# A change to a kernel

A Trainium2 kernel in Tile. Each change is traced through the code before it is run; then its result is given, and at the end why.

## The inputs

From the reference program:

~~~python
D_MODEL = 2048
BATCH = 1
SEQ = 256
DEPTH = 1
N_MIXERS = 3
N_HEADS = 16
HEAD_DIM = D_MODEL // N_HEADS
D_FF = 4 * D_MODEL
CONV_WIDTH = 31
MOBA_BLOCK = 256
MOBA_TOPK = 3
MOBA_Q_CHUNK = 16
FOX_Q_BLOCK = 128
NORM_EPS = 1e-6
NEG_INF = -1e30
LAYER_MIXERS = tuple(i % N_MIXERS for i in range(DEPTH))
N_CONV = LAYER_MIXERS.count(0)
N_MOBA = LAYER_MIXERS.count(1)
N_FOX = LAYER_MIXERS.count(2)
kernel_name = 'hybrid_conv_moba_fox_decoder'
_drawn_inputs = setup_inputs
def setup_inputs(seed: int = 0) -> dict:
    key = jax.random.key(seed)
    ks = iter(jax.random.split(key, 32))
    d = D_MODEL
    sd = d ** -0.5
    return {
        'x': _normal(next(ks), (BATCH, SEQ, d), 1.0),
        'c': _normal(next(ks), (BATCH, d), 1.0),
        'norm1_g': 1.0 + _normal(next(ks), (DEPTH, d), 0.02),
        'norm2_g': 1.0 + _normal(next(ks), (DEPTH, d), 0.02),
        'mod_w': _normal(next(ks), (DEPTH, d, 6 * d), 0.5 * sd),
        'mod_b': _normal(next(ks), (DEPTH, 6 * d), 0.02),
        'mlp_w1': _normal(next(ks), (DEPTH, d, D_FF), sd),
        'mlp_w2': _normal(next(ks), (DEPTH, D_FF, d), D_FF ** -0.5),
        'conv_w_in': _normal(next(ks), (N_CONV, d, 2 * d), sd),
        'conv_b_in': _normal(next(ks), (N_CONV, 2 * d), 0.02),
        'conv_dw_w': _normal(next(ks), (N_CONV, CONV_WIDTH, d), CONV_WIDTH ** -0.5),
        'conv_dw_b': _normal(next(ks), (N_CONV, d), 0.02),
        'conv_ln_g': 1.0 + _normal(next(ks), (N_CONV, d), 0.02),
        'conv_ln_b': _normal(next(ks), (N_CONV, d), 0.02),
        'conv_w_out': _normal(next(ks), (N_CONV, d, d), sd),
        'conv_b_out': _normal(next(ks), (N_CONV, d), 0.02),
        'moba_w_qkv': _normal(next(ks), (N_MOBA, d, 3 * d), sd),
        'moba_q_g': 1.0 + _normal(next(ks), (N_MOBA, HEAD_DIM), 0.02),
        'moba_k_g': 1.0 + _normal(next(ks), (N_MOBA, HEAD_DIM), 0.02),
        'moba_w_o': _normal(next(ks), (N_MOBA, d, d), sd),
        'fox_w_in': _normal(next(ks), (N_FOX, d, 4 * d + N_HEADS), sd),
        'fox_b_f': 2.0 + _normal(next(ks), (N_FOX, N_HEADS), 0.5),
        'fox_q_g': 1.0 + _normal(next(ks), (N_FOX, HEAD_DIM), 0.02),
        'fox_k_g': 1.0 + _normal(next(ks), (N_FOX, HEAD_DIM), 0.02),
        'fox_w_o': _normal(next(ks), (N_FOX, d, d), sd),
    }
def setup_inputs(seed=0):
    import zlib
    import numpy as np
    out = dict(_drawn_inputs(seed))
    spreads = {}
    factors = {'norm1_g': 4.607,
     'norm2_g': 3.335,
     'conv_b_in': 4.783,
     'conv_ln_g': 4.246,
     'conv_ln_b': 4.767,
     'conv_b_out': 2.942,
     'conv_dw_b': 7.004}
    for name, (base, spread) in spreads.items():
        noise = np.random.default_rng([zlib.crc32(name.encode()), seed]).standard_normal(out[name].shape)
        drawn = base * np.exp(spread * noise) if base else spread * noise
        out[name] = jnp.asarray(drawn.astype(out[name].dtype))
    for name, factor in factors.items():
        out[name] = (out[name] * factor).astype(out[name].dtype)
    return out
~~~

## The kernel

This version passes the check below. Parts that the changes do not touch are left out, as marked.

~~~python
from contextlib import ExitStack
from functools import partial
from itertools import chain
import concourse.bass as bass
import concourse.tile as tile
from concourse import mybir
from concourse._compat import with_exitstack
F32 = mybir.dt.float32
F32R = mybir.dt.float32r
AF = mybir.ActivationFunctionType
ALU = mybir.AluOpType
PSUM = bass.MemoryType.PSUM
P = 128
T = 256
D = 2048
KT = D // P
FF = 4 * D
QUARTERS = FF // D
# ... lines 19 to 46 left out
SHIFT = 2
# ... lines 48 to 58 left out
UNSCALED = 2
K_OUTER = [("out", 0), ("up", 0, 1)]
SIDE = 14
SPLIT_LOADS = [("col", SC1 * KT + KT - 1), ("col", SH1 * KT + KT - 1), ("first", KT - 1)]
POOLED = [("out", i) for i in range(6)] + [("up", 0, 1), ("up", 0, 2)]
IN_PSUM = range(1, 6)
LATE_GATE = {("up", 0): [0, 0, 0, 1, 1, 1, 1, 0], ("down", 0): [1, 0, 0, 0, 0, 1, 1, 0], ("down", 1): [0, 2, 0, 2, 2, 3, 0, 0]}
SEVEN = (1, 2, 3)
SUMS_AT = (2, 1, 3, 4)
# ... lines 68 to 76 stand in the diff
    nc = tc.nc
    const = ctx.enter_context(tc.tile_pool(name="const", bufs=1))
    wts = ctx.enter_context(tc.tile_pool(name="wts", bufs=1))
    acts = ctx.enter_context(tc.tile_pool(name="acts", bufs=1))
    scratch = ctx.enter_context(tc.tile_pool(name="scratch", bufs=1, space=bass.MemoryType.DRAM))
    tmp = ctx.enter_context(tc.tile_pool(name="tmp", bufs=2))
    ps = ctx.enter_context(tc.tile_pool(name="ps", bufs=2, space=PSUM))
    v = const.tile([P, NVEC], F32, name="v")
    cond = const.tile([P, KT, P], F32, name="cond")
# ... lines 86 to 90 left out
        at = VEC[name] + j
# ... lines 92 to 111 left out
    for i in range(2):
        p = ps.tile([P, 2, 2 * T], F32, name="mm", bufs=2)
# ... lines 114 to 117 left out
    cb = cond.rearrange("p k n -> p (k n)")
    nc.scalar.activation(cz[:, :, 3], col("c", 0, KT), AF.Silu)
    state = {"used": 0}
    modc = const.tile([P, 6 * KT], F32, name="modc")
    for w in (SC1, G1, SC2, G2):
        nc.vector.tensor_scalar(col("modb", w * KT, KT), col("modb", w * KT, KT), 1.0, None, op0=ALU.add)
# ... lines 124 to 131 left out
    HALF = KT // 2
# ... lines 133 to 139 left out
    def source(key):
        kind = key[0]
        if kind == "mod":
            return mod_r[ROWS.index(key[1]), key[2]]
        if kind == "tile":
            return mod_t[TILES.index(key[1])]
        if kind == "col":
            return mod_c[COLS.index(key[1])]
        if kind == "first":
            return w_first[key[1]]
        if kind == "in":
            return w_in[key[1] + key[2] * KT]
        if kind == "out":
            return w_out[2 * key[1] + key[2]]
        if kind == "up":
            return w1[key[1], key[2], key[3]]
        if kind == "down":
            return w2[key[1], key[2], key[3]]
        if kind == "seven":
            return w1[key[1], PLAIN[key[2]], key[3]]
        if kind == "x":
# ... lines 161 to 164 left out
    def top_up():
        while todo and waiting[home(todo[0])] < room[home(todo[0])]:
            key = todo.pop(0)
# ... lines 168 to 171 left out
            elif tag == "first":
                raw[key] = start_pool.tile([P, 2 * HELD, P], F32, name="first", bufs=FIRST)
            elif tag == "x":
# ... lines 175 to 179 left out
            with tc.issue_after(state["load"].ins) if "load" in state else ExitStack():
# ... lines 181 to 186 left out
    def take(key, hold=False):
# ... lines 188 to 191 left out
        return raw.pop(key)
# ... lines 193 to 195 left out
    def split_w(key, engine, w=None):
        w = take(key) if w is None else w
        if key[:2] == ("up", 0) and key[2] < UNSCALED:
            shown[key] = w
        halves = []
        for h in range(2):
            ks = slice(h * HALF, (h + 1) * HALF)
            hi = wts.tile([P, HALF, P], F32R, name="hi", bufs=6)
            lo = wts.tile([P, HALF, P], F32R, name="lo", bufs=6)
            with tc.issue_after(state["silu"]) if key == ("out", 1, 1) else ExitStack():
                with tc.issue_after(state["part"]) if key[0] == "in" and "part" in state else ExitStack():
                    state["w_hi"] = nc.scalar.activation(hi, w[:, ks, :], AF.Copy).ins
            by = nc.vector if key == ("in", HELD, 0) and h == 0 else engine
            with tc.issue_after(state["e_end"]) if key[0] == "out" and engine is nc.vector else ExitStack():
                with tc.issue_after(state["part_sum"]) if key[0] == "in" and "part_sum" in state else ExitStack():
                    end = by.tensor_tensor(lo, w[:, ks, :], hi.bitcast(F32), op=ALU.subtract)
            if by is nc.gpsimd:
                state["pool"] = end.ins
            else:
                state["w_lo_of"] = state.get("w_lo_of", [end.ins])[-1:] + [end.ins]
                state["w_lo"] = end.ins
            halves.append((hi, lo))
        parts[key] = halves
    def split_act(dst, src, on_act=True):
# ... lines 220 to 223 left out
        state["lo_end"] = nc.vector.tensor_tensor(dst[:, :, T : 2 * T], src, dst[:, :, 0:T].bitcast(F32), op=ALU.subtract).ins
    def mm(p, c, key, acts_of, ks=range(KT), merged=False):
        halves = parts[key]
        for k in ks:
            hi, lo = halves[k // HALF]
            m = acts_of[k // 2][:, k % 2, :]
            if merged:
                out_p, begin, end = p[:, c, 0:T], k == 0, k == KT - 1
                w = hi[:, k % HALF, :]
                nc.tensor.matmul(out_p, w, m[:, 0:T], start=begin, stop=False)
                nc.tensor.matmul(out_p, w, m[:, T : 2 * T], start=False, stop=False)
                state["mm_end"] = nc.tensor.matmul(out_p, lo[:, k % HALF, :], m[:, 0:T], start=False, stop=end)
                continue
            nc.tensor.matmul(p[:, c, :], hi[:, k % HALF, :], m, start=(k == 0), stop=(k == KT - 1))
            state["mm_end"] = nc.tensor.matmul(
                p[:, c, T : 2 * T], lo[:, k % HALF, :], m[:, 0:T], start=False, stop=(k == KT - 1),
                skip_group_check=True,
            )
    def mm_pair(p, job, k2):
        for third in (False, True):
            for j in range(2):
                k = 2 * k2 + j
                m = hl[k2][:, j, :]
                for c in range(2):
                    hi, lo = [w[:, k % HALF, :] for w in parts[job + (c,)][k // HALF]]
                    out_p = p[:, c, 0:T]
                    if third:
                        state["mm_end"] = nc.tensor.matmul(out_p, hi, m[:, T : 2 * T], start=False, stop=k == KT - 1)
                    else:
# ... lines 253 to 267 stand in the diff
            steps = [(k, r) for r in sums for k in range(HALF)]
        for k, (t, cs, p) in steps:
            hi, lo = [w[:, 4 * (k % 2) : 4 * (k % 2) + 4, :].rearrange("p k n -> p (k n)")[:, cs]
# ... lines 271 to 281 stand in the diff
            for task in tasks.pop(state["job"], []):
                task()
    def behind(c):
        return tc.issue_after(state.pop("turn_end")) if c and "turn_end" in state else ExitStack()
    def split_seven(q, m):
        name = {1: "x", 5: "x", 6: "x", 4: "x", 7: "w", 3: "z", 2: "y"}[m]
        if m == 1:
            for n in "xw":
                for c in range(2):
# ... lines 291 to 295 left out
        for c in range(2):
            if m in PLUS:
                with tc.issue_after(state["w_lo_of"][c]):
                    nc.vector.tensor_tensor(chain[name, c], chain[name, c], chain[PLUS[m], c], op=ALU.add)
            if m in (6, 4):
                release()
        for c in range(2):
# ... lines 303 to 306 left out
            if c == 0:
                run_tasks()
    def last_tile(name):
        return ("down", QUARTERS - 1) + TILE_OF[name]
    def split_eight(m):
        name = OPERAND[m]
        for n in {1: "xw", 7: "z", 2: "y"}.get(m, ""):
            chain[n] = take(last_tile(n), True)
        if m in PLUS:
            with tc.issue_after(state["w_lo"]):
# ... lines 317 to 336 stand in the diff
    def four_sums(x0, x1):
        a, b, c, d = [two() for _ in range(4)]
        for dst, src in ((a, x0), (b, x1)):
            nc.vector.tensor_tensor(dst, src[:, :, 0:T].bitcast(F32), src[:, :, T : 2 * T].bitcast(F32), op=ALU.add)
        one, two_ = slice(0, P), slice(P, 2 * P)
        for dst, y0, y1 in (
            (c[:, :, one], a[:, :, two_], b[:, :, two_]), (d[:, :, one], a[:, :, one], c[:, :, one]),
            (c[:, :, two_], a[:, :, two_], a[:, :, one]), (d[:, :, two_], b[:, :, one], d[:, :, one]),
        ):
# ... lines 346 to 376 stand in the diff
                      for w in parts["seven", q, m, k // 4][k // 2 % 2]]
            if m in (1, 2, 4):
                at = k + (HALF if m != 1 else 0)
                t = P if m == 4 else 0
                p_hi, p_lo = [hl[at // 2][:, at % 2, n : n + P] for n in (t, T + t)]
            else:
                s = sums_of[{5: 0, 6: 1, 7: 2, 3: 3}[m]][k // 4].rearrange("p a (b n) -> p (a b) n", b=2)[:, k % 4, :]
                p_hi, p_lo = s[:, 0:P], s[:, P : 2 * P]
            begin, end = k == 0 and m not in (2, 3), k == HALF - 1
            nc.tensor.matmul(p, p_hi, hi, start=begin, stop=False, skip_group_check=True)
            nc.tensor.matmul(p, p_hi, lo, start=False, stop=False, skip_group_check=True)
            nc.tensor.matmul(p, p_lo, hi, start=False, stop=end, skip_group_check=True)
    def make_sums(k2):
        a, b, c, d = four_sums(hl[k2], hl[k2 + 4])
        for ms, src, hi in (((0, 2), c, a), ((1, 3), d, b)):
            nc.scalar.activation(hi.bitcast(F32R), src, AF.Copy)
            nc.vector.tensor_tensor(src.bitcast(F32R), src, hi, op=ALU.subtract)
            for j, m in enumerate(ms):
                for h, part in enumerate((hi, src)):
                    nc.sync.dma_start(kept[m, :, 2 * k2 : 2 * k2 + 2, h, :], part[:, :, P * j : P * j + P])
    def load_sum(m):
        sums_of[m] = []
        for h in range(2):
            s = mp.tile([P, 2, 2 * T], F32R, name="u2", bufs=HALF)
            with tc.issue_after(state["load"].ins) if m in (1, 3) else ExitStack():
# ... lines 402 to 405 left out
    def turn(k2):
        b = two()
        nc.vector.transpose(b.rearrange("p a t -> p (a t)"), pair_of(xs, k2).rearrange("p a t -> p (a t)"))
        nc.sync.dma_start(turned[2 * k2 : 2 * k2 + 2].rearrange("k p t -> p k t"), b)
    def turn_out(flat, t, p):
        b = two().rearrange("p a t -> p (a t)")
# ... lines 412 to 417 left out
    def turn_block(q, n, sums):
        flat = new_flat()
        for t, _, p in sums:
            turn_out(flat, t, p)
        square(q, n, turn_in(flat))
    def turn_in(flat):
        halves = [two() for _ in range(2)]
        for h, s in enumerate(halves):
# ... lines 426 to 430 left out
        return halves
    def square(q, n, halves):
        for h, s in enumerate(halves):
# ... lines 434 to 436 left out
            else:
                nc.vector.scalar_tensor_tensor(s, s, 0.0, s, op0=ALU.max, op1=ALU.mult)
            k2 = 2 * n + h
            u2[k2] = mp.tile([P, 2, 2 * T], F32R, name="u2", bufs=HALF)
            split_act(u2[k2], s)
    def fetch(n):
        pieces = []
        for t in range(2):
            b = two().rearrange("p a t -> p (a t)")
# ... lines 446 to 455 left out
    def mod_chunk(nb, kg, w=None):
# ... lines 457 to 459 left out
        begin, end = b == 0 and kg == 0, nb == ends[group[0]] and kg == 3
        if begin:
            mod_finish()
            row_ps.append(ps.tile([P, 512], F32, name="row", bufs=1))
        for k in range(4):
            state["row_end"] = nc.tensor.matmul(
                row_ps[0][32 * k : 32 * k + 32, :], cz[:, 4 * kg + k, 3 - b : 35 - b], w[:, 4 * k : 4 * k + 4, :],
                start=begin, stop=end,
            )
        if end:
            r = tmp.tile([P, 512], F32, name="rowsb", bufs=1)
            with urgent(), tc.issue_after(state["hi_end"]):
                nc.scalar.activation(r, row_ps.pop(), AF.Copy)
# ... lines 473 to 481 left out
    def shift_row(at, w):
        if at == 0:
            row_ps.append(ps.tile([P, 512], F32, name="row", bufs=1))
# ... lines 485 to 490 left out
    def fold_shift():
        n = 2 * UNSCALED
        r = tmp.tile([P, 512], F32, name="rowsb", bufs=1)
        p = ps.tile([P, 512], F32, name="row", bufs=1)
        with urgent():
            nc.scalar.activation(r[:, 0 : n * P], row_ps.pop()[:, 0 : n * P], AF.Copy)
# ... lines 497 to 499 left out
    def mod_bias(at, n, src):
        cs = slice(at, at + n)
        which, k = divmod(at, KT)
        if which in amps:
            g = col("n1g" if which == SC1 else "n2g", k, n)
            nc.vector.tensor_tensor(src, src, col("modb", at, n), op=ALU.add)
            nc.vector.tensor_tensor(amps[which][:, k : k + n], src, g, op=ALU.mult)
        else:
            return nc.vector.tensor_tensor(modc[:, cs], src, col("modb", at, n), op=ALU.add)
    def mod_finish():
        while pending:
            ats, nj, r = pending.pop(0)
            n = len(ats)
            p = ps.tile([P, 512], F32, name="row", bufs=1)
            with urgent():
# ... lines 515 to 518 left out
                for b, at in enumerate(ats):
                    some = len(TILES) if at == TILES[0] else nj
                    with tc.issue_after(state["lo_end"]) if "lo_end" in state else ExitStack():
                        mod_bias(at, some, p[:, 0 : nj * n].rearrange("p (j n) -> p n j", n=n)[:, b, 0:some])
    def mod_col_halves(at):
# ... lines 524 to 526 left out
        for h in range(2):
            ks = slice(h * HALF, (h + 1) * HALF)
            in_order(lambda: nc.vector.scalar_tensor_tensor(
                w[:, ks, :], w[:, ks, :], 1.0, cond[:, ks, :], op0=ALU.mult, op1=ALU.mult, accum_out=accs[h]
            ))
        in_order(lambda: nc.vector.scalar_tensor_tensor(
            accs[0], accs[0], other, col("modb", at), op0=ALU.add, op1=ALU.add
        ))
        if which in amps:
            in_order(lambda: nc.vector.tensor_tensor(amps[which][:, k : k + 1], accs[0], col("n1g", k), op=ALU.mult))
    def mod_col(at, w=None):
# ... lines 538 to 540 left out
        if which == SC2:
            return nc.vector.scalar_tensor_tensor(w, w, 1.0, cb, op0=ALU.mult, op1=ALU.mult, accum_out=acc)
        if which == SH2 and "cond" in state:
            n = HALF * P
            for half, total in zip(state["cond"], (acc, rest2[:, k : k + 1])):
                nc.vector.scalar_tensor_tensor(w[:, 0:n], w[:, 0:n], 1.0, half, op0=ALU.mult, op1=ALU.mult, accum_out=total)
                w = w[:, n:]
            return None
        with tc.issue_after(state["e_end"]) if "e_end" in state else ExitStack():
            end = nc.vector.scalar_tensor_tensor(w, w, 1.0, cb, op0=ALU.mult, op1=ALU.mult, accum_out=acc)
        if which in amps:
            return nc.vector.scalar_tensor_tensor(
                amps[which][:, k : k + 1], acc, col("modb", at), col("n1g", k), op0=ALU.add, op1=ALU.mult
            )
        return end if which == SH2 else mod_bias(at, 1, acc)
# ... lines 556 to 559 left out
    def mods(keys):
        for key in keys:
            if key[0] == "mod":
                mod_chunk(*key[1:])
            elif key[0] == "tile":
# ... lines 565 to 569 left out
    def column_sum(p, tiles, first=True, last=True):
        for i, s in enumerate(tiles):
            end = nc.tensor.matmul(p, ones, s, start=first and i == 0, stop=last and i == len(tiles) - 1).ins
        return end
    def inverse_root(ms, src, scale, r, then=None):
        w = two()
# ... lines 576 to 581 left out
        nc.vector.scalar_tensor_tensor(ms, src, EPS / scale, q, op0=ALU.add, op1=ALU.mult)
        nc.vector.scalar_tensor_tensor(r, ms, 3.0 / scale, guess, op0=ALU.subtract, op1=ALU.mult)
# ... lines 584 to 586 left out
    def ps_two():
        return ps.tile([P, 2, T], F32, name="acc", bufs=2)
    def two():
        return tmp.tile([P, 2, T], F32, name="two", bufs=6)
# ... lines 591 to 596 left out
    hl = [None] * HALF
    def new_hl(k2):
        hl[k2] = acts.tile([P, 2, 2 * T], F32R, name="hl", bufs=HALF)
        return hl[k2]
    def scaled(k2, r):
        n = two()
        nc.vector.tensor_tensor(n, pair_of(xs, k2), spread(r), op=ALU.mult)
# ... lines 604 to 618 left out
    jobs = [("in", i) for i in range(KT)] + [("out", i) for i in range(HALF)]
    for q in range(QUARTERS):
        if q in SEVEN:
            jobs += [("up", q) + m if isinstance(m, tuple) else ("seven", q, m) for m in SEVEN_JOBS]
        else:
            jobs += [("up", q, i) for i in range(HALF)]
        if q < QUARTERS - 1:
            jobs += [("down", q, i) for i in (0, 2, 1, 3, 4, 5, 6, 7)]
        else:
            jobs += [("eight",) + m if isinstance(m, tuple) else ("down", q, m) for m in LAST_JOBS]
    def by_tokens(job):
        return job[0] == "down" or job[0] == "up" and job[1:] not in ((0, 0), (0, 1))
    quota = {("in", i): n for i, n in enumerate(LATE_IN)}
    quota.update({("out", i): LATE_OUT[i] for i in range(HALF)})
    after = {}
    for job in jobs:
        n = quota.get(job, 0)
        after[job], late = late[:n], late[n:]
# ... lines 637 to 652 left out
    for n, job in enumerate(jobs):
# ... lines 654 to 683 left out
    def evac(p, cs=slice(0, 2), out=None):
# ... lines 685 to 691 left out
    p = ps.tile([P, 512], F32, name="small", bufs=1)
    for k2 in range(HALF):
# ... lines 694 to 705 left out
        p = ps.tile([P, 512], F32, name="row", bufs=1)
# ... lines 707 to 712 left out
    for _ in range(2):
        p = ps.tile([P, 2, 2 * T], F32, name="mm", bufs=2)
        held += [pair(p[:, n, :]) for n in range(2)]
    held += [ps.tile([P, 2, T], F32, name="acc", bufs=2) for _ in range(2)]
    held += [pair(ps.tile([P, 512], F32, name=name, bufs=1)) for name in ("small", "row")]
# ... lines 718 to 729 left out
    def last_half(w, h, engine_end):
        hi, lo = [wts.tile([P, HALF, P], F32R, name=name, bufs=6) for name in ("hi", "lo")]
        with tc.issue_after(engine_end):
            end = nc.scalar.activation(hi, w[:, h * HALF : (h + 1) * HALF, :], AF.Copy).ins
# ... lines 734 to 737 left out
        for h, (hi, lo) in enumerate(halves):
# ... lines 739 to 757 left out
    for k in range(KT):
# ... lines 759 to 762 left out
        if c == 0:
            n = two()
            in_order(lambda: nc.vector.tensor_tensor(n, pair_of(xs, k // 2), spread(r1), op=ALU.mult))
            h2 = two()
# ... lines 767 to 775 left out
        with tc.issue_after(state["hi_end"]) if last else ExitStack():
# ... lines 777 to 779 left out
        state["hi_end"] = nc.scalar.activation(hl[k // 2][:, c, 0:T], h, AF.Copy).ins
# ... lines 781 to 786 left out
    last_mm(hl[HALF - 1][:, 1, :], ((hi_a, lo_a), (hi_b, lo_b)))
# ... lines 788 to 801 left out
    def tap(out, acc, ct, j):
        s, w = tap_of(ct, j)
        if j == 0:
            end = nc.vector.tensor_scalar(out, s, w, col("dwb", ct), op0=ALU.mult, op1=ALU.add)
        elif acc is None and ct < UNSHIFTED:
            end = nc.vector.tensor_scalar(out, s, w, None, op0=ALU.mult)
        elif acc is None:
            end = nc.vector.scalar_tensor_tensor(out, s, w, state["small"][:, T : 2 * T], op0=ALU.mult, op1=ALU.add)
        else:
            end = nc.vector.scalar_tensor_tensor(out, s, w, acc, op0=ALU.mult, op1=ALU.add)
        state["tap"] = end.ins
    def join(out, acc, s):
        nc.vector.tensor_tensor(out, acc, s, op=ALU.add)
    def one_sum(ct):
        acc = ps_two()[:, 0, :]
# ... lines 817 to 819 left out
    def two_sums(ct):
        accs = [ps_two()[:, 0, :] for _ in range(2)]
# ... lines 822 to 828 left out
    def shared_taps(n):
        at, total = POOL_TILE, cv(POOL_TILE)
        slots = [cvs[3][:, m, :] for m in range(4)] + [cv(11)]
        slots += [cp.tile([P, T], F32, name="part", bufs=2) for _ in range(n - len(slots))]
        with urgent(), tc.issue_after(state["sg"].ins), tc.issue_after(state["pool"]):
# ... lines 834 to 839 left out
            for part in slots[:n]:
                state["part_sum"] = nc.gpsimd.tensor_tensor(total, total, part, op=ALU.add).ins
    def stream():
        for pair in PAIRS:
            for _ in zip(*[one_sum(ct) for ct in pair]):
# ... lines 845 to 849 left out
    def advance(n):
        for _ in range(n):
            next(conv_taps, None)
    def find_shift():
        state["small"] = ps.tile([P, 512], F32, name="small", bufs=1)
        p = state["small"][:, 0:T]
        end = column_sum(p, [cv(k) for k in range(SHIFT)])
        state["shift"] = cp.tile([P, T], F32, name="shift", bufs=1)
        for dst in (state["small"][:, T : 2 * T], state["shift"]):
            nc.scalar.activation(dst, p, AF.Copy, scale=-1.0 / (SHIFT * P))
        return end
    def add_shift(tiles, n):
        by = state["small"][:, None, T : 2 * T].to_broadcast([P, n, T])
        return nc.vector.tensor_tensor(tiles, tiles, by, op=ALU.add).ins
    def sum_round(pairs, first=False, last=()):
        for n, tiles in enumerate(zip(*pairs)):
            for m, t in enumerate(tiles):
                g = 2 * n + m
                state["stats_end"] = nc.tensor.matmul(
                    state["small"][32 * g : 32 * g + 32, 0:T], ones[:, 0:32], t, start=first, stop=m in last,
# ... lines 870 to 874 left out
    def fold_stats(sums):
        st = ps.tile([P, 2, 2 * T], F32, name="mm", bufs=2)
        for n in range(2):
            nc.tensor.matmul(st[:, n, 0:T], col("fold", n * P, P), sums, start=True, stop=False)
        return st
    def add_stats(st, pairs, last):
        for n, (d, q) in enumerate(pairs):
# ... lines 882 to 885 left out
    def copy_wide(ct, both=True):
        wides[ct] = cp.tile([P, 4, T + 28], F32, name="wide", bufs=2)
        for q in range(4):
            for g in range(4):
                dst = wides[ct][32 * q : 32 * q + 32, g, :]
                src = u[ct][32 * g : 32 * g + 32, q : q + T + 28]
                if both and g % 2 and g + q > 1:
# ... lines 893 to 896 left out
    def make_diag(ct):
        diags[ct] = cp.tile([P, 32, 32], F32, name="diag", bufs=2)
        at = PE_TILES.index(ct)
        with tc.issue_after(state["pool"]):
            nc.gpsimd.tensor_tensor(
# ... lines 902 to 904 left out
                op=ALU.mult,
            )
    def pe_conv(ct, sq=None):
        wide = wides.pop(ct)
        diag = diags.pop(ct)
        p = ps.tile([P, 2, 2 * T], F32, name="mm", bufs=2)[:, 0, 0:T] if sq is None else ps_two()[:, 0, :]
# ... lines 911 to 916 left out
        with urgent():
            if ct >= 14:
                state["cv_end"] = nc.vector.scalar_tensor_tensor(
                    cv(ct), p, col("dwb", ct), state["shift"], op0=ALU.add, op1=ALU.add
# ... lines 921 to 925 left out
    def gate(i, t2):
        sg = two()[:, 0, :]
        state["sg"] = nc.scalar.activation(sg, t2[:, 1, :], AF.Sigmoid, bias=col("b_in", KT + i))
        u[i] = ubufs[i % len(ubufs)]
        state["gated"] = nc.vector.scalar_tensor_tensor(
            u[i][:, PAD : PAD + T], t2[:, 0, :], col("b_in", i), sg, op0=ALU.add, op1=ALU.mult
        ).ins
        return sg
    def mix(ct):
        with tc.issue_after(find_shift()) if ct == SHIFT_AT else ExitStack():
            pe_conv(ct)
    with urgent():
        split_w(jobs[HELD] + (0,), nc.gpsimd)
# ... lines 939 to 943 left out
        with tc.issue_after(state["sg"].ins):
            split_w(jobs[HELD] + (1,), nc.gpsimd)
# ... lines 946 to 949 left out
    def at_job(at, f, *args):
        tasks.setdefault(at, []).append(partial(f, *args))
    def read_block(at, q, n, flat):
        with tc.issue_after(state["load"].ins) if n > 1 else ExitStack():
            halves = turn_in(flat)
        at_job(at, square, q, n, halves)
    def block_out(at, q, n, sums):
        flat = new_flat()
        for t, _, p in sums:
# ... lines 959 to 961 left out
        else:
            at_job(at + 1, read_block, at + 2, q, n, flat)
    def after_seven(at, q, m):
        if m == 6:
            nc.vector.tensor_tensor(kept_of[1], bank[6], kept_of[1], op=ALU.subtract)
            nc.vector.tensor_tensor(kept_of[7], bank[7], kept_of[1], op=ALU.add)
            nc.vector.tensor_tensor(kept_of[1], bank[3], kept_of[1], op=ALU.add)
            flats = kept_of["flats"] = [new_flat() for _ in range(2)]
            turn_out(flats[1], 0, kept_of[1])
            nc.vector.tensor_tensor(kept_of[5], kept_of[5], kept_of[7], op=ALU.add)
            turn_out(flats[1], 1, kept_of[5])
            at_job(at + 1, read_block, at + 3, q, 0, flats[1])
        if m == 2:
            turn_out(kept_of["flats"][0], 0, bank[2])
        if m == 4:
            nc.vector.tensor_tensor(kept_of[7], bank[4], kept_of[7], op=ALU.subtract)
            turn_out(kept_of["flats"][0], 1, kept_of[7])
            read_block(at + 2, q, 2, kept_of["flats"][0])
    def scale_y(s, at, piece):
        nc.vector.tensor_tensor(s, s, cb[:, at], op=ALU.mult)
        nc.vector.tensor_tensor(s, s, piece, op=ALU.add)
    tasks = {}
    state["job"] = KT + HALF - 2
    chain, sums_of, kept_of, last_sums = {}, {}, {}, {}
    for n, job in enumerate(jobs):
# ... lines 987 to 990 left out
        if n < len(jobs) - 1:
            splits(jobs[n + 1])
        for d, ahead, ms in ((2, ("seven", 1), (0, 2)), (1, ("seven", 7), (3,)), (1, ("up", 2), (1,))):
            if n < len(jobs) - d and jobs[n + d][::2] == ahead and jobs[n + d][1] in SEVEN:
# ... lines 995 to 1002 left out
        kind, i = job[0], job[-1]
        if kind == "seven":
            if i == 1:
                bank = {m: ps.tile([P, 512], F32, name=name, bufs=1) for m, name in ((1, "small"), (5, "row"))}
                bank.update({m: ps_two().rearrange("p a t -> p (a t)") for m in (6, 7)})
                bank.update({2: bank[1], 3: bank[5], 4: bank[7]})
                kept_of.update({1: tmp.tile([P, 512], F32, name="rowsb", bufs=1),
                                5: mp.tile([P, 512], F32, name="q5", bufs=1), 7: pad[:, 0:512]})
            mm_seven(bank[i], job[1], i)
            with urgent():
                if i in (1, 5):
                    nc.scalar.activation(kept_of[i], bank[i], AF.Copy)
            if i in (6, 2, 4):
                at_job(n + 1, after_seven, n + 1, job[1], i)
# ... lines 1017 to 1042 stand in the diff
            mm(p, 0, job + (0,), xa, range(SIDE))
            for at in range(2 * UNSCALED):
                shift_row(at, shown.pop(("up", 0, at // 2, at % 2)))
            fold_shift()
            mm(p, 0, job + (0,), xa, range(SIDE, KT))
            mm(p, 1, job + (1,), xa)
        elif job == ("out", 0):
            for k2 in range(HALF):
                with tc.issue_after(state["row_end"].ins) if k2 == 1 else ExitStack():
                    mm_pair(p, job, k2)
# ... lines 1053 to 1055 left out
        elif job in K_OUTER:
            for k2 in range(HALF):
                for c in range(2):
                    mm(p, c, job + (c,), xa if plain else hl, range(2 * k2, 2 * k2 + 2))
        elif kind == "in":
            rows = [key for key in after[job] if key[0] != "col"] if i < KT - 1 else []
            for c in range(2) if i < KT - 1 else (1, 0):
                for ks in (range(HALF), range(HALF, KT)):
                    with tc.issue_after(state.pop("rows_end")) if "rows_end" in state else ExitStack():
                        mm(p, c, job + (c,), hl, ks, i == KT - 1)
            if not CONV_AT.get(n):
                with tc.issue_after(state["mm_end"].ins):
# ... lines 1068 to 1074 stand in the diff
        with tc.issue_after(state["mm_end"].ins) if kind == "in" else ExitStack():
            mod_finish()
        if n == KT - 3:
            for key in cols_in:
                w = take(key)
                with tc.issue_after(state["tap"]):
                    state["col"] = mod_col(key[1], w).ins
        if n == KT - 2:
            scale_col(scales[0])
# ... lines 1084 to 1086 left out
        if kind == "in":
            with urgent(), tc.issue_after(state["col"]) if n >= KT - 3 else ExitStack():
# ... lines 1089 to 1093 left out
            if n == KT - 4:
                nc.gpsimd.tensor_tensor(cv(POOL_TILE), cv(POOL_TILE), state["shift"], op=ALU.add)
# ... lines 1096 to 1100 left out
            if n == KT - 1:
                state["e_end"] = nc.vector.tensor_tensor(cv(12), cv(12), state["shift"], op=ALU.add).ins
# ... lines 1103 to 1127 left out
            sq15 = two()
# ... lines 1129 to 1134 left out
            sums = two()[:, 0, :]
            with urgent(), tc.issue_after(state["conv_end"].ins):
                sum_round([(cv(k), sq[:, k - 12, :]) for k in (12, 13)], last=(1,))
                sum_round([(cv(14), sq[:, 2, :])], last=(0,))
                nc.scalar.activation(sums, state["small"][:, 0:T], AF.Copy)
# ... lines 1140 to 1144 left out
            with urgent(), tc.issue_after(state["row_end"].ins):
                st = fold_stats(sums)
# ... lines 1147 to 1163 left out
            nc.vector.tensor_tensor(gb, modc[:, G1 * KT : G1 * KT + KT], col("b_out", 0, KT), op=ALU.mult)
            with urgent():
                mu = cvp.tile([P, T], F32, name="mu")
                mu2 = cvp.tile([P, T], F32, name="mu2")
                factor = ps.tile([P, 512], F32, name="small", bufs=1)
# ... lines 1169 to 1171 left out
                nc.vector.scalar_tensor_tensor(ms, st[:, 1, 0:T], 1.0 / D, mu2, op0=ALU.mult, op1=ALU.subtract)
                r = inverse_root(ms, ms, 1.0, factor[:, 0:T], AF.Silu)
            for k2 in range(HALF):
                e = two()
                if k2 == 0:
                    with urgent():
                        nc.gpsimd.tensor_tensor(e, pair_of(cvs, 0), spread(mu), op=ALU.subtract)
                        new_hl(0)
                        f = [ps_two()[:, 0, :] for _ in range(2)]
                        for c in range(2):
                            nc.vector.tensor_tensor(e[:, c, :], e[:, c, :], r, op=ALU.mult)
                        for c in range(2):
                            with tc.issue_after(state["hi_end"]) if c else ExitStack():
                                nc.scalar.activation(f[c], e[:, c, :], AF.Silu, bias=col("lnb", c), scale=col("lng", c))
                            state["hi_end"] = nc.scalar.activation(hl[0][:, c, 0:T], f[c], AF.Copy).ins
                            nc.vector.tensor_tensor(
                                hl[0][:, c, T : 2 * T], f[c], hl[0][:, c, 0:T].bitcast(F32), op=ALU.subtract
                            )
                    continue
                f = ps_two()
                with urgent():
                    nc.gpsimd.tensor_tensor(e, pair_of(cvs, k2), spread(mu), op=ALU.subtract)
                    state["e_end"] = nc.vector.tensor_tensor(e, e, spread(r), op=ALU.mult).ins
# ... lines 1195 to 1207 left out
            mp = ctx.enter_context(tc.tile_pool(name="mlp", bufs=1, side="right"))
            u2 = [None] * HALF
            sums = {}
# ... lines 1211 to 1213 left out
        if kind == "out":
# ... lines 1215 to 1218 left out
            with urgent():
                for c in range(2):
                    k = 2 * i + c
                    with tc.issue_after(state["next_hi"]) if i == HALF - 2 else ExitStack():
                        nc.scalar.activation(t2[:, c, :], t2[:, c, :], AF.Identity, scale=mcol(G1, k), bias=gb[:, k : k + 1])
                nc.vector.tensor_tensor(xp, t2, xp, op=ALU.add)
            ss = two()
            nc.scalar.activation(ss, xp, AF.Square)
            if i == 0:
                nc.gpsimd.tensor_tensor(sqacc, ss[:, 0, :], ss[:, 1, :], op=ALU.add)
            elif i < HALF - 1:
                for c in range(2):
                    nc.gpsimd.tensor_tensor(sqacc, sqacc, ss[:, c, :], op=ALU.add)
            a = two()
# ... lines 1233 to 1237 left out
            xa[i] = mp.tile([P, 2, 2 * T], F32R, name="u2", bufs=HALF)
            split_act(xa[i], a)
            if i == IN_PSUM[0]:
                state["cond"] = []
                for h in range(2):
                    half = ps.tile([P, 2, 2 * T], F32, name="mm", bufs=2).rearrange("p a b -> p (a b)")
                    with tc.issue_after(state["silu"]):
                        nc.scalar.activation(half, cb[:, h * HALF * P : (h + 1) * HALF * P], AF.Copy)
# ... lines 1246 to 1251 left out
            if i == HALF - 1:
                mod_finish()
                cs = slice(SH2 * KT, SH2 * KT + KT)
                nc.vector.tensor_tensor(rest2, rest2, col("modb", SH2 * KT, KT), op=ALU.add)
                nc.vector.tensor_tensor(modc[:, cs], modc[:, cs], rest2, op=ALU.add)
                nc.scalar.activation(shz[:, :, 0], modc[:, SH2 * KT : SH2 * KT + KT], AF.Copy)
                sp = ps.tile([P, 512], F32, name="small", bufs=1)
# ... lines 1259 to 1261 left out
        elif kind == "up":
            if job[1:] == (0, 0):
                for k2 in range(HALF):
                    modulate(k2, scaled(k2, r2), SH2, SC2, ps_two())
            if plain:
                with urgent():
                    t2 = evac(p)
                    a = two()
                    nc.vector.tensor_tensor(t2, t2, spread(r2), op=ALU.mult)
                    for c in range(2):
                        at = 2 * i + c
                        nc.scalar.activation(t2[:, c, :], t2[:, c, :], AF.Relu, bias=shc[:, at : at + 1])
                    nc.vector.tensor_tensor(a, t2, t2, op=ALU.mult)
                u2[i] = mp.tile([P, 2, 2 * T], F32R, name="u2", bufs=HALF)
# ... lines 1276 to 1281 stand in the diff
            mods(after[job])
            if job[1] == 0:
                if i == 0:
                    turned = scratch.tile([KT, P, T], F32, name="turned")
                    y = xs.rearrange("p k t -> p (k t)").rearrange("p (b f) -> p b f", b=2)
                turn(i)
# ... lines 1288 to 1296 stand in the diff
                with tc.issue_after(state["w_lo"]):
                    make_sums(SUMS_AT.index(i))
            if job == ("down", 1, 5):
                gates = scratch.tile([1, D], F32, name="gates")
                with tc.issue_after(state["load"].ins):
                    nc.sync.dma_start(gates[0].rearrange("(k p) -> p k", p=P), modc[:, G2 * KT : G2 * KT + KT])
            if job == ("down", 1, 7):
                with tc.issue_after(state["load"].ins):
                    nc.sync.dma_start(cb, gates.to_broadcast([P, D]))
# ... lines 1306 to 1309 left out
                continue
            for t, cs, p in sums.pop((kind, i // 2)):
                at = slice(512 * (i // 2) + cs.start, 512 * (i // 2) + cs.stop)
                s = y[:, t, at]
                if job[1] == 0:
                    nc.scalar.activation(s, p, AF.Copy)
                elif job[1] < QUARTERS - 1:
                    state["drain"] = nc.vector.tensor_tensor(s, p, s, op=ALU.add).ins
                    if job[1] == 2 and i < HALF - 1:
# ... lines 1319 to 1330 stand in the diff
    import concourse.bacc as bacc
    from concourse.bass_utils import run_bass_kernel_spmd
    def cols(a):
        return np.asarray(a).reshape(-1, P).T
    def blocks(w):
        kk, n = w.shape
        return np.ascontiguousarray(w.reshape(kk // D, KT, P, n // P, P).transpose(3, 0, 2, 1, 4))
    dww = np.asarray(conv_dw_w)[0].reshape(TAPS, KT, P).transpose(2, 1, 0).reshape(P, KT * TAPS)
    taps = np.zeros((32, D), np.float32)
# ... lines 1340 to 1352 left out
    w2 = np.asarray(mlp_w2)[0].reshape(QUARTERS, 2, 2, 4, P, 4, 512).transpose(0, 5, 1, 2, 4, 3, 6)
    w2 = np.ascontiguousarray(w2.reshape(QUARTERS, KT // 2, 2, P, KT, P))
    w1_tiles = blocks(np.asarray(mlp_w1)[0])[0 : KT // 4, 0]
    w1 = np.asarray(mlp_w1)[0].reshape(2, 2, 4, P, QUARTERS, 4, 512).transpose(4, 5, 0, 1, 3, 2, 6)
    w1 = np.ascontiguousarray(w1.reshape(QUARTERS, KT // 2, 2, P, KT, P))
# ... lines 1358 to 1375 left out
    aps = [nc.dram_tensor(n, a.shape, F32, kind="ExternalInput").ap() for n, a in arrays.items()]
    out = nc.dram_tensor("out", (P, 2, D), F32, kind="ExternalOutput").ap()
# ... lines 1378 to 1382 left out
~~~

## The check

Each version is built for the chip and then run in the instruction-level simulator with its race detector on. The run must end, and the outputs must be finite and agree with the reference within bounds. A version can fail by a data race, a semaphore race, a deadlock, NaN or inf, wrong values, a read of memory that it has not written, or a refusal by the build. The simulator fills memory that was never written with NaN and refuses most reads of bytes that still belong to an earlier tile. Tile gives a tile its slot at its first write; tiles of one tag take their slots in the order in which the code first writes them, while other ready work may be reordered; a deadlock over slots is found when the kernel is built.

## Change 1, to the kernel above

~~~diff
--- before.py
+++ after.py
@@ -68,9 +68,9 @@
 SEVEN_JOBS = (1, 5, 7, (2,), 3, (3,), 6, (6,), 2, 4, (7,))
 PLAIN = {"x": 4, "w": 0, "z": 1, "y": 5}
 PLUS = {5: "w", 7: "z", 6: "z", 4: "y"}
-LAST_JOBS = (0, 2, (1,), 4, (5,), (7,), 5, (3,), (6,), 6, (2,), (4,), 7)
-ENDS_HALF = [("down", QUARTERS - 1, i) for i in (0, 2)]
-TILE_OF = {"x": (3, 0), "w": (1, 0), "z": (1, 1), "y": (3, 1)}
+LAST_JOBS = (4, (1,), 6, (5,), (7,), (3,), 5, (6,), (2,), 1, (4,), 3, 7)
+TILE_OF = {"x": (2, 0), "w": (0, 0), "z": (0, 1), "y": (2, 1)}
+MORE = {(0, 0): (1, ALU.add), (0, 1): (5, ALU.add), (1, 1): (7, ALU.subtract)}
 OPERAND = {1: "x", 5: "x", 6: "x", 4: "x", 7: "w", 3: "z", 2: "y"}
 @with_exitstack
 def conv_block(ctx: ExitStack, tc: tile.TileContext, x, vec, dwq, c_row, mod_r, mod_t, mod_c, w_first, w_in, w_out, w1, w2, out):
@@ -253,15 +253,14 @@
                         nc.tensor.matmul(out_p, hi, m[:, 0:T], start=k == 0, stop=False)
                         nc.tensor.matmul(out_p, lo, m[:, 0:T], start=False, stop=False)
     def regions(job):
-        if job[:2] != ("down", QUARTERS - 1) or job[2] < 4:
+        if job[:2] != ("down", QUARTERS - 1):
             p = ps.tile([P, 2, 2 * T], F32, name="mm", bufs=2)
             return [(t, slice(0, 512), p[:, t, :]) for t in range(2)]
+        if job[2] < 4:
+            return [(t, slice(0, 512), bank[m]) for t, m in enumerate(((3, 6), (2, 4))[job[2] // 2])]
         if job[2] == 4:
-            return [(t, slice(0, 512), ps_two().rearrange("p a t -> p (a t)")) for t in range(2)]
-        halves = [ps_two()[:, 0, :], ps.tile([P, 512], F32, name="small", bufs=1)[:, 0:T]]
-        return [(0, slice(0, 512), ps_two().rearrange("p a t -> p (a t)"))] + [
-            (1, slice(n * T, n * T + T), p) for n, p in enumerate(halves)
-        ]
+            state["both"] = [ps.tile([P, 2, 2 * T], F32, name="mm", bufs=2) for _ in range(2)]
+        return [(t, slice(0, 512), p[:, job[2] // 2 - 2, :]) for t, p in enumerate(state["both"])]
     def mm_tokens(sums, job, acts_of, last):
         steps = [(k, r) for k in range(HALF) for r in sums]
         if last:
@@ -271,11 +270,12 @@
                       for w in parts[job + (k // 4,)][k // 2 % 2]]
             at = HALF * (job[2] % 2) + k
             m = acts_of[at // 2][:, at % 2, :]
-            begin, end = at == 0, at == (HALF if job in ENDS_HALF else KT) - 1
+            begin, end = at == 0 or job == ("down", QUARTERS - 1, 1) and t == 1 and at == HALF, at == KT - 1
+            shared = job[:2] == ("down", QUARTERS - 1)
             p_hi, p_lo = [m[:, n : n + P] for n in (t * P, T + t * P)]
-            nc.tensor.matmul(p, p_hi, hi, start=begin, stop=False)
-            nc.tensor.matmul(p, p_hi, lo, start=False, stop=False)
-            nc.tensor.matmul(p, p_lo, hi, start=False, stop=end)
+            nc.tensor.matmul(p, p_hi, hi, start=begin, stop=False, skip_group_check=shared)
+            nc.tensor.matmul(p, p_hi, lo, start=False, stop=False, skip_group_check=shared)
+            nc.tensor.matmul(p, p_lo, hi, start=False, stop=end, skip_group_check=shared)
     def run_tasks():
         state["job"] += 1
         with tc.issue_after(state["w_lo"]), tc.issue_after(state["w_hi"]):
@@ -317,20 +317,23 @@
                 nc.vector.tensor_tensor(chain[name], chain[name], chain[PLUS[m]], op=ALU.add)
         if m in (6, 4):
             release()
+        if m == 1:
+            run_tasks()
         split_w(("eight", m), nc.vector, chain[name])
         if m in (7, 4):
             release()
-        run_tasks()
+        if m != 1:
+            run_tasks()
     def mm_eight(p, m):
         for k in range(4):
             hi, lo = [w[:, 4 * (k % 2) : 4 * (k % 2) + 4, :].rearrange("p k n -> p (k n)") for w in parts["eight", m][k // 2]]
             if m in (1, 2, 4):
-                at, t = HALF + k + (0 if m == 1 else 4), P if m == 4 else 0
+                at, t = k + (0 if m == 1 else 4), P if m == 4 else 0
                 p_hi, p_lo = [u2[at // 2][:, at % 2, n : n + P] for n in (t, T + t)]
             else:
                 t = P if m in (7, 3) else 0
                 p_hi, p_lo = [last_sums[k // 2, m in (6, 3)][:, k % 2, n : n + P] for n in (t, T + t)]
-            begin, end = k == 0 and m not in (2, 3, 4), k == 3
+            begin, end = k == 0 and m not in (2, 3), k == 3
             nc.tensor.matmul(p, p_hi, hi, start=begin, stop=False, skip_group_check=True)
             nc.tensor.matmul(p, p_hi, lo, start=False, stop=False, skip_group_check=True)
             nc.tensor.matmul(p, p_lo, hi, start=False, stop=end, skip_group_check=True)
@@ -346,31 +349,26 @@
             nc.vector.tensor_tensor(dst, y0, y1, op=ALU.subtract)
         return a, b, c, d
     def make_last_sums(k2):
-        _, _, c, d = four_sums(u2[4 + k2], u2[6 + k2])
+        _, _, c, d = four_sums(u2[k2], u2[2 + k2])
         for j, src in enumerate((c, d)):
             last_sums[k2, bool(j)] = acts.tile([P, 2, 2 * T], F32R, name="hl", bufs=HALF)
             split_act(last_sums[k2, bool(j)], src)
-    def finish(t, n, p, more, op=ALU.add):
-        at = slice(512 * n, 512 * n + 512)
-        g = two().rearrange("p a t -> p (a t)")
-        nc.vector.tensor_tensor(g, p, more, op=op)
-        nc.vector.tensor_tensor(g, g, cb[:, at], op=ALU.mult)
-        state["y_end"] = nc.vector.tensor_tensor(y[:, t, at], y[:, t, at], g, op=ALU.add)
-        nc.sync.dma_start(out[:, t, at], y[:, t, at])
-    def after_eight(m):
-        if m == 6:
-            v = two().rearrange("p a t -> p (a t)")
-            w = kept_of[7]
-            nc.vector.tensor_tensor(v, bank[6], kept_of[1], op=ALU.subtract)
-            nc.vector.tensor_tensor(w, bank[7], v, op=ALU.add)
-            nc.vector.tensor_tensor(v, v, kept_of[5], op=ALU.add)
-            finish(0, 0, whole[0][0], v)
-            nc.vector.tensor_tensor(kept_of[5], kept_of[5], w, op=ALU.add)
-            finish(1, 0, whole[0][1], kept_of[5])
-        if m == 2:
-            finish(0, 1, whole[1][0], kept_of[1])
-        if m == 4:
-            finish(1, 1, whole[1][1], kept_of[7], ALU.subtract)
+    def after_eight():
+        v, w = kept_of[1], kept_of[7]
+        nc.vector.tensor_tensor(v, bank[6], v, op=ALU.subtract)
+        nc.vector.tensor_tensor(w, bank[7], v, op=ALU.add)
+        nc.vector.tensor_tensor(kept_of[5], kept_of[5], w, op=ALU.add)
+    def finish(n, t, cs, p):
+        at = slice(512 * n + cs.start, 512 * n + cs.stop)
+        s = y[:, t, at]
+        g = two().rearrange("p a t -> p (a t)")[:, cs]
+        with tc.issue_after(state["y_end"].ins) if "y_end" in state else ExitStack():
+            if (n, t) in MORE:
+                m, op = MORE[n, t]
+                nc.vector.tensor_tensor(g, p, kept_of[m], op=op)
+            nc.vector.tensor_tensor(g, g if (n, t) in MORE else p, cb[:, at], op=ALU.mult)
+        state["y_end"] = nc.vector.tensor_tensor(s, s, g, op=ALU.add)
+        nc.sync.dma_start(out[:, t, at], s)
     def mm_seven(p, q, m):
         for k in range(HALF):
             hi, lo = [w[:, 4 * (k % 2) : 4 * (k % 2) + 4, :].rearrange("p k n -> p (k n)")
@@ -1017,26 +1015,23 @@
             continue
         if kind == "eight":
             if i == 1:
-                whole = {b: [p for _, _, p in sums.pop(("down", b))] for b in range(2)}
                 kept_of.update({1: tmp.tile([P, 512], F32, name="rowsb", bufs=1),
                                 5: mp.tile([P, 512], F32, name="q5", bufs=1), 7: pad[:, 0:512]})
-                bank = {3: whole[0][0], 2: whole[1][0], 4: whole[1][1]}
-            if i in (1, 5, 7, 6):
-                bank[i] = ps.tile([P, 512], F32, name="small" if i in (1, 7) else "row", bufs=1)
+                bank = {m: ps.tile([P, 512], F32, name=name, bufs=1) for m, name in ((1, "small"), (5, "row"))}
+                bank.update({m: ps_two().rearrange("p a t -> p (a t)") for m in (7, 6)})
+                bank.update({2: bank[1], 3: bank[5], 4: bank[7]})
             mm_eight(bank[i], i)
             with urgent():
                 if i in (1, 5):
                     nc.scalar.activation(kept_of[i], bank[i], AF.Copy)
-            if i == 4:
-                after_eight(4)
-            elif i in (6, 2):
-                at_job(n + 1, after_eight, i)
+            if i == 6:
+                at_job(n + 1, after_eight)
             continue
         if kind == "out" and i > 0:
             p = ps_two()
         elif not by_tokens(job):
             p = ps.tile([P, 2, 2 * T], F32, name="mm", bufs=2)
-        if by_tokens(job) and i % 2 == 0:
+        if by_tokens(job) and (i % 2 == 0 or job[:2] == ("down", QUARTERS - 1) and i < 4):
             sums[kind, i // 2] = regions(job)
         plain = kind == "up" and job[1] == 0 and i < UNSCALED
         if job == ("up", 0, 0):
@@ -1068,7 +1063,7 @@
                     mods(rows)
                 state["rows_end"] = state["row_end"].ins
         elif by_tokens(job):
-            mm_tokens(sums[kind, i // 2], job, u2 if kind == "down" else hl, job[:2] == ("down", QUARTERS - 1) and i >= HALF - 2)
+            mm_tokens(sums[kind, i // 2], job, u2 if kind == "down" else hl, n == len(jobs) - 1)
         else:
             for c in range(2):
                 mm(p, c, job + (c,), hl, merged=kind == "out")
@@ -1276,6 +1271,8 @@
                 split_act(u2[i], a)
             elif i % 2 and job[1] in SEVEN:
                 at_job(n + 1, block_out, n + 1, job[1], i // 2, sums.pop((kind, i // 2)))
+                for k2 in range(2) if job == ("up", QUARTERS - 1, 7) else ():
+                    at_job(n + 1, make_last_sums, k2)
             elif i % 2:
                 with urgent():
                     turn_block(job[1], i // 2, sums.pop((kind, i // 2)))
@@ -1288,9 +1285,6 @@
         else:
             with tc.issue_after(state["w_lo"]), tc.issue_after(state.get("drain", state["w_lo"])):
                 mods(after[job])
-            if job == ("down", QUARTERS - 1, 2):
-                for k2 in range(2):
-                    at_job(n + 1, make_last_sums, k2)
             if job[1] == 0 and i in SUMS_AT:
                 if i == SUMS_AT[0]:
                     kept = scratch.tile([4, P, HALF, 2, P], F32, name="kept")
@@ -1319,12 +1313,10 @@
                         scale_y(s, at, pieces[i // 2][t])
                     elif job[1] == 2:
                         at_job(n + 4, scale_y, s, at, pieces[i // 2][t])
+                elif i in (1, 5):
+                    at_job(n + 1, finish, i // 2, t, cs, p)
                 else:
-                    g = two().rearrange("p a t -> p (a t)")[:, cs]
-                    with tc.issue_after(state["y_end"].ins) if "y_end" in state else ExitStack():
-                        nc.vector.tensor_tensor(g, p, cb[:, at], op=ALU.mult)
-                    state["y_end"] = nc.vector.tensor_tensor(s, s, g, op=ALU.add)
-                    nc.sync.dma_start(out[:, t, at], s)
+                    finish(i // 2, t, cs, p)
 def kernel(x, c, norm1_g, norm2_g, mod_w, mod_b, mlp_w1, mlp_w2, conv_w_in, conv_b_in, conv_dw_w,
            conv_dw_b, conv_ln_g, conv_ln_b, conv_w_out, conv_b_out, **unused):
     import numpy as np
~~~

### Trace

1. Hunks in order.
- Constants: `LAST_JOBS` reordered; `ENDS_HALF` gone; `TILE_OF` moved to block tiles (2,·) and (0,·); new `MORE`.
- `regions`: last-quarter jobs 1 and 3 use `bank`; jobs 4 to 7 use two "mm" tiles in `state["both"]`.
- `mm_tokens`: start, stop and `skip_group_check` changed.
- `split_eight`: for m = 1, `run_tasks` comes before the split.
- `mm_eight`, `make_last_sums`: u2[0..3] in place of u2[4..7]; m = 4 now starts its group.
- `after_eight`, `finish`: combination split in two, keyed by `kept_of` and `MORE`.
- "eight" branch: banks 1/2 in "small", 5/3 in "row", 7/4 and 6 in "acc".
- Regions are also made for odd jobs below 4; `last` means the last job; `make_last_sums` is queued after ("up", 3, 7); jobs 1 and 5 finish by task.

2. Algebra. Tile key (i, c) has block i//2, K half i%2, and `parts[job + (k // 4,)]` makes c the K quarter within the half. So x is block 1, quarter 0; w block 0, quarter 0; z block 0, quarter 1; y block 1, quarter 1, all in K half 0. The old set was the same in half 1. `mm_eight` reads at = k (u2[0..1]) for m = 1 and k+4 (u2[2..3]) for m = 2, 4; sums come from u2[k2] and u2[2+k2]. Everything moves by one half together, and jobs 1 and 3 supply at = 8..15. The product order 1, 5, 7, 3, 6, 2, 4 is unchanged, so the in-place `PLUS` updates of x and w keep their order. The shift is consistent.

3. Output combination. Old block 0, t0: whole + P3 + (P6−P1) + P5. New: bank3 is the "row" bank holding P5, then P3 without start, then job 1; `MORE[0,0]` adds kept 1 = P6−P1. Equal. Block 0, t1: old whole + P5 + w with w = P7+P6−P1; new bank6 restarted by job 1, plus kept 5 = P5+w. Equal. Block 1, t0: old whole + P2 + P1; new bank1 = P1+P2+job 3, no `MORE`. Equal. Block 1, t1: old whole + P4 − w; new bank4 + job 3 − kept 7. Equal, signs included.

4. PSUM flags. m = 1 and 5 start their banks; each output is [128, 512] fp32, a whole 2 KiB bank over four quadrants. m = 2 and 3 have `begin` false, so they add where bits are set, as the Trainium skill's PSUM page states. m = 4 now has `begin` true at k = 0, clearing P7. Job 1 at k = 0 has at = 8 = HALF: t = 1 starts, t = 0 does not. Job 3 starts neither, which is right after m = 2 and m = 4. Jobs 4 and 6 start at at = 0 and stop only at at = 15 in jobs 5 and 7, with no read between. Jobs 4/5 use bank half 0 of each "mm" tile, jobs 6/7 half 1, so no start clears another group. `skip_group_check=shared` covers groups resumed after a stop.

5. Are banks read before being overwritten? `kept_of[1]` and `kept_of[5]` are copied right after their products, before m = 2 and 3. `at_job(n + 1, after_eight)` from m = 6 runs in the loop of eight 2, reading bank6 and bank7; job 1 restarts bank6 in the next loop, and m = 4 restarts bank7 after that. Tile tracks the read-then-write dependence. `finish` for job 1 runs in the loop of eight 4, after `after_eight` has made kept 5 and kept 1. Job 3's `finish` is immediate and reads kept 7, unchanged since. Closed.

6. Task timing. Call N the loop of down 4: then eight 1 = N+1, down 6 = N+2, eight 5 = N+3, 7 = N+4, 3 = N+5, down 5 = N+6. The printed `state["job"]` start and "n + 1" convention place a task at n in loop n, ahead of that loop's matmuls. u2[2..3] come from ("up", 3, 3), squared in the loop of seven 2 if its block takes the printed `else`. u2[0..1] are queued by m = 6 at `at + 3`, the loop of ("up", 3, 7), N−1. Both precede `make_last_sums` at N and down 4 at N. u2[4..5] are squared at N+1; u2[6..7] follow block 3, whose branch is partly left out, but the first consumer is down 5 at N+6. Closed on what is printed.

7. PSUM slots. Down 4 takes both "mm" slots. Their last owners are up blocks 1 and 3; block 3 is read in `block_out`, a task at N, which `split_eight(1)` runs before `regions`. Moving `run_tasks` ahead of `split_w` also makes it follow down 4's `w_lo`, not eight 1's. "small", "row" and "acc" previously held the seven-product banks; their last printed reader is `after_seven` for m = 4 at N−1. `bank` is rebound only at N+1, so that late lookup sees the old dictionary. Total 4 + 2 + 1 + 1 = 8 banks, as before.

8. "hl" slots: eight, held by hl, the last of them until ("up", 3, 7) finishes at N−1. Four `last_sums` tiles, first written from loop N, take released ones; no later code reads `hl`. Closed.

9. "two" has 6 slots; can the earlier `make_last_sums` deadlock? At N, two are held by block 2's `turn_in` from N−1 until its square at N+1. Block 3 may hold two more (that branch is left out). `four_sums` wants four. In the worse case a and b fit and c waits for a square that the code writes later. The squares need no new "two" tile; they need u2 slots and follow a later `w_lo`/`w_hi`. At the latest these are down 6's, whose hi/lo slots (6 each) need down 4's matmuls. Down 4 needs u2[0..3], split weights and the "mm" slots released by `block_out`, none of which waits on c. Eight 1 needs neither last sum. So other ready work can run the squares ahead, freeing c; no cycle appears. Eight 5 at N+3 is the first reader of `last_sums`.

10. Weights. `release` counts are one at m = 7, one at m = 6, two at m = 4, for four held tiles x, w, z, y; unchanged. The load order lines are left out; the hi/lo first writes follow `jobs`, as the PE reads do.

11. `finish` operands. `tensor_tensor(g, p, kept_of[m])` has one PSUM input and one SBUF input, within the skill's one-PSUM-input rule. For block 1 t0 and blocks 2 and 3, p multiplies `cb` directly; g is written before it is read. All eight (block, t) pairs come out once: jobs 5, 1, 3, 7. No task is queued past the last loop: job 1's at eight 4, job 5's at eight 6. `kept_of[7]` in `pad` is last used by `after_seven` at N−1.

12. Weighing. Values, flags and lifetimes all close. The riskiest new access is `make_last_sums` one job after the last up block, for slots of "two"; it closes because down 4 and the squares do not depend on it. Left-out `splits` and load-order lines keep some doubt. The forecast is a pass.

Verdict before the run: it passes the check (chance of passing: 80 in 100).

### Result

The version passed the check.

## Why change 1 passed

A near version read memory that it had not written, or went out of bounds:

~~~text
RuntimeError: Attempt to read data for psum tensor mm_8227 (id: 107) accessed memory that's potentially conflicting with
  - mm_7819 (line 257, id: 101)
~~~

From that version to this one:

~~~diff
--- before.py
+++ after.py
@@ -1032,5 +1032,5 @@
         elif not by_tokens(job):
             p = ps.tile([P, 2, 2 * T], F32, name="mm", bufs=2)
-        if by_tokens(job) and (i % 2 == 0 or ("down", QUARTERS - 1, i - 1) not in jobs and job[1] == QUARTERS - 1):
+        if by_tokens(job) and (i % 2 == 0 or job[:2] == ("down", QUARTERS - 1) and i < 4):
             sums[kind, i // 2] = regions(job)
         plain = kind == "up" and job[1] == 0 and i < UNSCALED
~~~

The change makes two odd jobs call `regions`, because the last quarter runs down jobs 1 and 3 without 0 and 2. The easiest break is giving regions to an odd job whose even partner did run. The passing line is `if by_tokens(job) and (i % 2 == 0 or job[:2] == ("down", QUARTERS - 1) and i < 4):`, so only down 1 and 3 gain regions, and these are views of `bank`.

The near line tested `("down", QUARTERS - 1, i - 1) not in jobs and job[1] == QUARTERS - 1`, without the kind. ("up", 3, 3) meets it: its quarter is 3 and ("down", 3, 2) is absent. ("up", 3, 7) does not, since ("down", 3, 6) is present. So ("up", 3, 3) replaced `sums["up", 1]` with a fresh "mm" tile. Its matmuls have `at` from 8 to 15, and `at == 0` never holds, so no start initialised that tile; up 2's half sum stayed in the discarded one.

The message reports a read of `mm_8227` conflicting with `mm_7819`, from the "mm" allocation in `regions`. That `mm_8227` is the replacement is likely; the message names no job. The checker's rule, from the message, refuses such a read. In the passing version, down 1 and 3 continue banks that m = 3, 2 and 4 left filled, except t = 1 of job 1, which starts at `at == HALF`.

The trace in hindsight. Steps 3 to 5 decided it for down 1 and 3: the banks hold the right products when the two jobs continue them. The place the near version broke was not tested: step 1 notes regions for odd jobs below 4, which is too wide because the line admits only the last quarter's down jobs, and no step checks that ("up", 3, 3) stays outside the new condition.

Step 1, "`LAST_JOBS` reordered", is false: down 0 and 2 were also replaced by down 1 and 3. The other counts hold on recounting.

Steps 6, 9 and 10 rested partly on left-out lines: block 3's branch, the slots of "two", and the load order. The pass settles those doubts for the build and this simulator run; the chip was not run.

To carry over. When an allocation condition for accumulated regions is widened, evaluate it for every job kind that reaches it, and check that no job whose first matmul does not start its group receives a fresh tile.
